# A change to a kernel

A Trainium2 kernel in raw Bass. Each change is traced through the code before it is run; then its result is given, and at the end why.

## The inputs

From the reference program:

~~~python
D_MODEL = 1024
BATCH = 1
SEQ = 256
DEPTH = 1
PLE_DIM = 256
DIFF_HEADS = 4
DIFF_HEAD_DIM = 64
DIFF_WIDTH = DIFF_HEADS * 2 * DIFF_HEAD_DIM
MOBA_HEADS = 8
MOBA_HEAD_DIM = 64
MOBA_WIDTH = MOBA_HEADS * MOBA_HEAD_DIM
MOBA_BLOCK = 256
MOBA_TOPK = 3
ROT_DIM = 16
ROPE_THETA = 500000.0
Q_CHUNK = 128
N_BRANCHES = 2
IN_COLS = 4 * DIFF_WIDTH + 4 * MOBA_WIDTH + N_BRANCHES * D_MODEL
EPS = 1e-6
SUBLN_EPS = 1e-5
D_MIX = D_MODEL
HEAD_DIM = 64
NSA_HEADS = 8
NSA_KV_HEADS = 2
NSA_WIDTH = NSA_HEADS * HEAD_DIM
KV_W = NSA_KV_HEADS * HEAD_DIM
CONV_GROUPS = 8
CONV_WIDTH = D_MIX - NSA_WIDTH
CONV_K = 3
CMP_BLK = 32
CMP_STRIDE = 16
SEL_BLK = 64
SEL_TOPN = 8
WINDOW = 512
Q_BLK = 64
FORCE_SCORE = 1e4
REL_BUCKETS = 32
REL_MAX_DIST = 128
PEER_HEADS = 8
PEER_NKEYS = 128
PEER_EXPERTS = PEER_NKEYS * PEER_NKEYS
PEER_QDIM = 128
PEER_TOPK = 16
PEER_CHUNK = 128
IN_COLS_2 = sum(IN_SIZES)
SPLIT_POINTS = tuple(int(v) for v in np.cumsum(IN_SIZES)[:-1])
def setup_inputs(seed=0):
    out = dict(first_inputs(seed))
    for name, value in second_inputs(seed + 1).items():
        if name != "x":
            out[name + "_2"] = value
    return out
def setup_inputs(seed=0):
    import zlib
    import numpy as np
    out = dict(_drawn_inputs(seed))
    spreads = {}
    factors = {'norm_g': 4.678,
     'lambda_k1': 6.171,
     'lambda_q2': 6.301,
     'lambda_k2': 2.765,
     'subln_g': 8.0,
     'ln_ffn_g_2': 4.019,
     'cmp_pe_k_2': 8.0,
     'cmp_pe_v_2': 3.416,
     'norm_attn_g_2': 4.507,
     'norm_conv_g_2': 4.831}
    for name, (base, spread) in spreads.items():
        noise = np.random.default_rng([zlib.crc32(name.encode()), seed]).standard_normal(out[name].shape)
        drawn = base * np.exp(spread * noise) if base else spread * noise
        out[name] = __import__('jax').numpy.asarray(drawn.astype(out[name].dtype))
    for name, factor in factors.items():
        out[name] = (out[name] * factor).astype(out[name].dtype)
    return out
~~~

## The kernel

This version passes the check below. Parts that the changes do not touch are left out, as marked.

~~~python
from contextlib import ExitStack
import numpy as np
import concourse.bass as bass
from concourse import mybir
F32 = mybir.dt.float32
F32R = mybir.dt.float32r
BF16 = mybir.dt.bfloat16
U32 = mybir.dt.uint32
ALU = mybir.AluOpType
ACT = mybir.ActivationFunctionType
AX = mybir.AxisListType.X
P = 128
T = 256
TT = T // P
D = 1024
KC = D // P
DH = 64
HEADS = 8
# ... lines 19 to 24 left out
EPS, SUBLN_EPS = 1e-6, 1e-5
# ... lines 26 to 34 left out
RING = 4
HSLOT = D // 2
TRI = P + T
# ... lines 38 to 41 left out
FIRST2 = [f"nq{b}" for b in range(4)] + ["kc", "vc", "ks", "kw", "nv", "gt"]
SLOTS_OF = {"dv": 4, "mv": 4, "nv": 2}
ROWS = {"dv": (4, 512, T), "mv": (4, 512, T), "nv": (2, T, T)}
def plan():
    steps = [("norm", 0), ("small",)]
    fill, mod = list(FILL1), list(range(24))
# ... lines 48 to 52 left out
    for p in range(8):
# ... lines 54 to 58 left out
        steps += [("proj", fill.pop(0))]
        steps.append(("pv", p))
# ... lines 61 to 68 stand in the diff
    steps += [("soft", 8), ("proj", fill.pop(0)), ("cmpt",)]
# ... lines 70 to 91 left out
STEPS, SLOTS = plan()
NSLOT = len(SLOTS)
SLOT_AT = {}
for _n, (_s, _i) in enumerate(SLOTS):
    SLOT_AT.setdefault(_s, _n)
SPLIT = {_n: _k for _k, _n in enumerate(n for n, (s, _) in enumerate(SLOTS) if s[0] not in ("ple", "cmpk", "cmpv"))}
NSPLIT = len(SPLIT)
SLOT_OF_SPLIT = {_k: _n for _n, _k in SPLIT.items()}
POOL_TILES = 48
QUADS = T // 4
COPY_LAG = 4
# ... lines 103 to 105 left out
PAR = {}
# ... lines 107 to 110 left out
    PAR[_name] = (_at, _at + _w)
    _at += _w
NPAR = _at
# ... lines 114 to 120 left out
def block_program(nc, x_t, p_t, params, consts, weights, c_rows, mods, w2k, w2v, pe, keys, u_t, v_rows, final_rows,
                  bias_dram, g_dram, out_t):
    with ExitStack() as ctx:
        def sb(name, shape, dt=F32):
            return ctx.enter_context(nc.sbuf_tensor(name, shape, dt))
        def sem(name):
            return ctx.enter_context(nc.semaphore(name))
        psum = ctx.enter_context(nc.psum_tensor("psum", [P, 8, 512], F32))
        arena = sb("arena", [P, P, T])
        ring = sb("ring", [P, RING, D])
        xres = sb("xres", [P, KC, T])
        w_hi = sb("w_hi", [P, 4, HSLOT], F32R)
        w_lo = sb("w_lo", [P, 4, HSLOT], F32R)
        h_hi = sb("h_hi", [P, KC, T], F32R)
        h_lo = sb("h_lo", [P, KC, T], F32R)
        s_sb = sb("s_sb", [P, TT * 2 * HEADS * NKEYS])
        par = sb("par", [P, NPAR])
        ident = sb("ident", [P, P])
        iota = sb("iota", [P, P])
        ones = sb("ones", [P, P])
        valid = sb("valid", [P, TT])
        mod = sb("mod", [P, 48])
        gm = sb("gm", [P, 2, KC])
        std = sb("std", [P, T])
        rstd = sb("rstd", [P, T])
        small = sb("small", [P, 64])
        nmax = sb("nmax", [P, 2, 4])
        sums = sb("sums", [P, 2, 4])
        rsum = sb("rsum", [P, 2, 4])
        gsig = sb("gsig", [P, TT, 24])
# ... lines 151 to 157 stand in the diff
            return arena[:, a, :] if n == 1 else arena[:, a:a + n, :]
        def flat(a, n):
            return arena[:, a:a + n, :].rearrange("p a b -> p (a b)")
        QK, RAW, DV, MV, SIL, SIG, OT = 0, 16, 32, 36, 40, 48, 64
        SC, PT, EX, SQ, MERGED, PLE, PTOK, TAB, MSK, REL = 72, 78, 88, 94, 102, 110, 118, 120, 122, 124
        SHEET, NQ, KS, KW, KCW, VCW, NV, CONV = 0, 16, 20, 21, 22, 25, 28, 30
        CSC, CPT, CBIAS, BD, H1, PROD = 42, 44, 46, 48, 50, 52
        QP = 112
# ... lines 166 to 172 stand in the diff
        best_v = blk(106).rearrange("p (i h k) -> p i h k", i=TT, h=HEADS)
# ... lines 174 to 179 left out
        rel_c = flat(REL, 4)[:, 0:TRI + 512]
# ... lines 181 to 192 left out
        def sc_of(p):
            return flat(SC + 3 * (p % 2), 3).rearrange("p (m c) -> p m c", m=2)
        def ex_of(p):
# ... lines 196 to 202 stand in the diff
        def cmp_of(k):
            return flat(P - 16 + 8 * k, 8).rearrange("p (h k a) -> p h k a", h=HEADS, k=TOPK)
# ... lines 205 to 229 left out
        def abuf(n):
            return psum[:, n % 2, 0:T]
# ... lines 232 to 238 left out
        sheet_in = sem("sheet_in")
# ... lines 240 to 246 left out
        rel_read = sem("rel_read")
        rel_done = sem("rel_done")
        a_done = sem("a_done")
        a_read = sem("a_read")
        v_done = sem("v_done")
        v_read = sem("v_read")
        mod_in = [sem(f"mod_in{i}") for i in range(2)]
        mod_done = sem("mod_done")
        mod_ready = sem("mod_ready")
# ... lines 256 to 259 left out
        half_used = sem("half_used")
        t_ready = sem("t_ready")
        th_done = sem("th_done")
        part_hi = sem("part_hi")
# ... lines 264 to 271 stand in the diff
        sin_done = sem("sin_done")
# ... lines 273 to 287 left out
        o_ready = sem("o_ready")
        x_ready = sem("x_ready")
# ... lines 290 to 334 left out
        a_order, v_order = [], []
# ... lines 336 to 342 stand in the diff
                a_order += [s + (j,) for j in range(TT)]
# ... lines 344 to 357 left out
            elif k == "mix":
                a_order += [s]
            if k == "merge":
# ... lines 361 to 373 stand in the diff
            return {"merge": (blk(OT + c), (sub_done, 3 * c + 3) if c < 4 else (o_ready, c - 3),
                              (a_done, filled("proj", "gb7"))),
# ... lines 376 to 415 left out
        first_2 = SPLIT[SLOT_AT[("proj", "nq0")]]
        WIDE = ("merge", "out1", "gate", "out2", "wq")
        def ahead(s):
            if s[0] == "soft":
                later = [x for x in STEPS[STEPS.index(s):] if x[0] == "proj"]
                return ahead(later[0]) if later else -1
            if s == ("scores", 9):
                return SPLIT[SLOT_AT[("proj", "cb0")]]
            if s == ("proj", "gt"):
                return SPLIT[SLOT_AT[s]]
# ... lines 426 to 437 stand in the diff
            def load_slot(n):
# ... lines 439 to 454 left out
            sp.dma_start(rel_c[0:33, :], consts[0:33, CST["rev"][0]:CST["fwd"][1]]).then_inc(small_in, 16)
            sp.dma_start(blk(PTOK, 2), p_t).then_inc(small_in, 16)
            sp.dma_start(c_act, c_rows).then_inc(small_in, 16)
            for n in range(2, RING):
# ... lines 459 to 465 stand in the diff
                    for w in range(2):
                        sp.dma_start(win_of(w)[:, 2, :], pe[w]).then_inc(cmp_in, 16)
                load_slot(n)
            def load_tile(src, base, s, n, waits):
# ... lines 470 to 505 left out
        def _(pe_):
# ... lines 507 to 510 left out
            def take_a(n):
                if n >= 2:
                    pe_.wait_ge(a_read, n - 1)
                return abuf(n)
            def take_v(n):
                if n >= 4:
                    pe_.wait_ge(v_read, n - 3)
                return vbuf(n)
            def mm(out, lhs, rhs, start, stop, **kw):
                return nc.tensor.matmul(out, lhs, rhs, start=start, stop=stop, **kw)
            def sum_squares(n, sq, chunks, ready):
                out = take_a(n)
                for c in range(chunks):
                    ready(c)
# ... lines 525 to 539 stand in the diff
                for c in range(chunks):
                    ready(c)
                    last = mm(out, w[:, width + c * P:width + c * P + P], rhs[:, c, :], c == 0, c == chunks - 1)
                last.then_inc(done, 1)
            def split_mms(out, half, at, rhs, first, last):
                w1, w0 = w_hi[:, half, at:at + P], w_lo[:, half, at:at + P]
                mm(out, w1, rhs[0], first, False)
                mm(out, w1, rhs[1], False, False)
                return mm(out, w0, rhs[0], False, last)
            def half_ready(k, b, low=None):
                pe_.wait_ge(hi_done, 2 * k + b + 1)
                who, value = low or ((lo0_done, lo1_done)[b], k + 1)
                pe_.wait_ge(who, value)
                return (2 * k + b) % 4
            def split_projection(n, k, ready, take=take_a, done=a_done):
                out = take(n)
                for b in range(2):
                    half = half_ready(k, b)
                    for c4 in range(4):
                        c = 4 * b + c4
# ... lines 560 to 565 stand in the diff
                pe_.wait_ge(a_read, filled("proj", rope_blocks[b]))
                out = take_v(VT[("rope", rope_blocks[b])])
                mm(out, perm, blk(RAW + b), True, True).then_inc(v_done, 1)
            pending = []
            for s in STEPS:
                kind = s[0]
# ... lines 572 to 598 stand in the diff
                    jobs, width, cols = ROWS[s[1]]
                    k0, slots = SPLIT[SLOT_AT[s]], SLOTS_OF.get(s[1], 1)
                    take, at, done = (take_v, VT, v_done) if jobs == 4 else (take_a, AT, a_done)
                    pe_.wait_ge(h_ready, 8 if jobs == 4 else 16)
                    out = [take(at[s + (j,)]) for j in range(jobs)]
                    each = HSLOT // width
                    for x in range(2 * slots):
                        half = half_ready(k0 + x // 2, x % 2)
                        for j in range(jobs):
# ... lines 608 to 616 left out
                            if x == 2 * slots - 1:
                                last.then_inc(done, 1)
                        if x < 2 * slots - 1:
# ... lines 620 to 626 stand in the diff
                            rope_turn(pending.pop(0))
                elif kind == "gates":
                    pe_.wait_ge(a_read, filled("proj", "gt"))
# ... lines 630 to 633 left out
                elif kind == "scores":
# ... lines 635 to 637 left out
                    if p < 8:
                        pe_.wait_ge(rope_done, 16)
                        pe_.wait_ge(v_read, VT[("proj", "mv", 3)] + 1)
                        base = QK if p < 4 else QK + 8
                        b = p % 4
# ... lines 643 to 649 stand in the diff
                    out = scb(p)
# ... lines 651 to 655 left out
                elif kind == "turn":
                    p = s[1]
                    pe_.wait_ge(probs_done, p + 1)
# ... lines 659 to 665 stand in the diff
                                                       ex_of(p)[:, m, c * P:c * P + P], ident[:, :])
# ... lines 667 to 717 left out
                elif kind in ("out1", "out2"):
                    for nb in range(KC):
                        split_projection(VT[s + (nb,)], SPLIT[SLOT_AT[s]] + nb, part_ready(kind), take_v, v_done)
                        if kind == "out2" and nb >= 2:
                            add_square(3, nb - 2)
                elif kind == "gate":
# ... lines 724 to 730 stand in the diff
                    pe_.wait_ge(a_read, filled("proj", ("kc", "vc")[which]))
# ... lines 732 to 738 left out
                elif kind in ("cmpk1", "cmpv1"):
# ... lines 740 to 751 left out
                    last.then_inc(a_done, 1)
# ... lines 753 to 758 stand in the diff
                                at = (i * 4 + r) * CMP_PAD
                                last = mm(psum[:, 6 + g, at:at + CMP_PAD], blk(NQ + r)[DH * g:DH * g + DH, P * i:P * i + P],
# ... lines 761 to 883 left out
        def _(act):
# ... lines 885 to 888 left out
            def square(src, dst, done):
                nc.scalar.activation(dst, src, ACT.Square).then_inc(done, 1)
# ... lines 891 to 920 left out
            def high_parts(kind, chunks):
                for c in chunks:
                    src, made, free = part_of(kind, c)
                    act.wait_ge(*made)
                    act.wait_ge(*free)
# ... lines 926 to 938 stand in the diff
                    for b in range(2):
# ... lines 940 to 942 left out
            for s in STEPS:
# ... lines 944 to 948 left out
                if kind in WIDE:
                    for j in range(KC):
# ... lines 951 to 953 left out
                        if kind == "gate":
                            act.wait_ge(v_read, VT[("merge", 2 * j + 1)] + 1)
                            empty(AT[s + (j,)], blk(SIG + j), ACT.Sigmoid)
# ... lines 957 to 963 stand in the diff
                    nc.scalar.activation(small[:, 2:4], small[:, 0:2], ACT.Exp).then_inc(cact_ready, 1)
                    nc.scalar.activation(c_act, c_act, ACT.Silu).then_inc(cact_ready, 1)
                elif kind == "norm":
                    k = s[1]
# ... lines 968 to 996 stand in the diff
                    act.wait_ge(a_done, AT[s] + 1)
                    nc.scalar.activation(gsig[:, :, :], abuf(AT[s]).rearrange("p (i n) -> p i n", i=TT)[:, :, 0:24],
# ... lines 999 to 1002 left out
                elif kind == "proj" and s[1] in ("kc", "vc"):
                    act.wait_ge(a_done, AT[s] + 1)
                    win = win_of(0 if s[1] == "kc" else 1)
                    for g in range(2):
                        src = abuf(AT[s])[DH * g:DH * g + DH, :]
# ... lines 1008 to 1040 left out
                elif kind == "pv":
                    p = s[1]
                    empty(AT[s], blk(OT + (p if p < 8 else 4 + (p - 9) // 2)))
                    if p < 4:
                        act.wait_ge(a_read, filled("pv", p))
                        act.wait_ge(a_done, filled("norm", 0, "ssq"))
# ... lines 1047 to 1053 stand in the diff
                        n = AT[s + (j,)]
                        act.wait_ge(a_done, n + 1)
                        nc.scalar.activation(flat(SQ + 2 * j, 2), psum[:, n % 2, :], ACT.Sqrt, scale=1.0 / P,
                                             bias=eps_c[:, 1:2]).then_inc(a_read, 1)
# ... lines 1058 to 1085 left out
                elif kind == "mix":
                    if s[1] == 0:
                        act.wait_ge(a_done, filled("gates"))
                        for b in range(4):
                            act.wait_ge(conv_done, b + 1)
# ... lines 1091 to 1097 stand in the diff
                elif kind == "route":
                    for n in range(2):
                        high_u(n, n, True)
                    for x in range(4):
                        i, first = x // 2, 4 * (x % 2)
# ... lines 1103 to 1192 left out
            for n in range(28, 48):
                high_v(n % 4, n, False)
                high_act(n % 4, n, None, False)
                if n < 32:
# ... lines 1197 to 1199 left out
                    nc.scalar.activation(x_rows[:, k // 2, half_of(k % 2)], psum[:, XBANKS[k], :], ACT.Copy).then_inc(xt_read, 1)
                if n in (40, 41):
                    b = n - 40
# ... lines 1203 to 1209 stand in the diff
                                     accum_out=small[:, 16 + k:17 + k]).then_inc(row_squared, 1)
# ... lines 1211 to 1214 left out
        def _(pool):
            def low(k, half, src, hi_value, done):
                pool.wait_ge(hi_done, hi_value)
                nc.gpsimd.tensor_tensor(w_lo[:, half, :], src, w_hi[:, half, :].bitcast(F32), ALU.subtract)\
                    .then_inc(done, 1)
            def load_mod(m):
                if m >= 2:
                    pool.wait_ge(mod_done, m - 1)
                pool.dma_start(flat(MODR[24 <= m < 40] + 4 * (m % 2), 4), mods[m]).then_inc(mod_in[m % 2], 16)
# ... lines 1224 to 1229 stand in the diff
                    k_lo += 1
                if kind in WIDE:
                    for j in range(KC):
                        while k_lo <= ahead_in(s, j):
                            src = ring[:, SLOT_OF_SPLIT[k_lo] % RING, HSLOT:D]
# ... lines 1235 to 1238 left out
                            load_mod(m)
# ... lines 1240 to 1255 stand in the diff
                    skew = bass.AP(bias_dram.tensor, bias_dram.offset + P - 1,
                                   [[HEADS * TRI - 1, P], [TRI, HEADS], [1, T]])
                    pool.dma_start(sheet, skew).then_inc(sheet_in, 16)
                elif kind == "ple":
                    pool.wait_ge(a_done, filled("pv", 7))
                    load_mod(24)
                    load_mod(25)
                elif kind == "proj" and s[1] in rope_blocks:
                    b = rope_blocks.index(s[1])
# ... lines 1265 to 1270 stand in the diff
                        pool.wait_ge(inv_done, p + 1)
                    else:
                        pool.wait_ge(gated_done, p - 7)
                    for m in range(2):
                        for i in range(TT):
                            cols = slice(0, P) if i == 0 else slice(P, TRI)
                            n = 2 * m + i
# ... lines 1278 to 1285 stand in the diff
                        pool.wait_ge(a_read, filled("proj", f"ch{b}"))
                        nc.gpsimd.tensor_tensor(blk(CONV + 4 + b), blk(CONV + 4 + b), blk(CONV + 8 + b), ALU.mult)\
# ... lines 1288 to 1316 left out
        def _(dve):
# ... lines 1318 to 1320 left out
            def inverse(std_value, ready):
                dve.wait_ge(a_read, std_value)
                v.reciprocal(rstd[:, :], std[:, :]).then_inc(rstd_ready, 1)
                dve.wait_ge(rstd_ready, ready)
# ... lines 1325 to 1328 left out
            def modulation(m):
                dve.wait_ge(mod_in[m % 2], 16 * (m // 2 + 1))
                dve.wait_ge(cact_ready, 2)
                if m:
                    dve.wait_ge(mod_done, m)
                v.tensor_tensor_reduce(junk, flat(MODR[24 <= m < 40] + 4 * (m % 2), 4), c_act, 1.0, pcol("b_mod", m),
                                       ALU.mult, ALU.add, mod[:, m:m + 1]).then_inc(mod_done, 1)
            def rope(b):
# ... lines 1337 to 1339 left out
                v.tensor_tensor(tmp, vbuf(n), sin_t, ALU.mult).then_inc(v_read, 1)
                dve.wait_ge(v_read, n + 1)
                dve.wait_ge(cos_done, b + 1)
# ... lines 1343 to 1348 stand in the diff
                while k_lo <= last:
                    low(2 * k_lo % 4, ring[:, SLOT_OF_SPLIT[k_lo] % RING, 0:HSLOT], 2 * k_lo + 1)
                    k_lo += 1
# ... lines 1352 to 1357 left out
            for s in STEPS:
# ... lines 1359 to 1365 left out
                if kind == "small":
# ... lines 1367 to 1372 left out
                    v.tensor_tensor(small[:, 4:5], small[:, 3:4], small[:, 2:3], ALU.subtract).then_inc(lam_step, 1)
                    dve.wait_ge(lam_step, 3)
                    v.tensor_scalar(small[:, 5:6], small[:, 4:5], -LAM_INIT, None, ALU.add).then_inc(lam_step, 1)
# ... lines 1376 to 1442 stand in the diff
                    lows(NSPLIT - 1)
# ... lines 1444 to 1453 left out
                elif kind == "scores":
                    p = s[1]
# ... lines 1456 to 1461 stand in the diff
                        v.scalar_tensor_tensor(sc, scb(p), SCALE, m3, ALU.mult, ALU.add).then_inc(masked_done, 1)
                    else:
                        if p == 8:
                            dve.wait_ge(sheet_in, 32)
                        j = (p - 8) // 2
                        bias = sheet[:, j:j + 5:4, :]
# ... lines 1468 to 1529 left out
                elif kind == "out1":
                    for nb in range(KC):
                        lows(ahead_in(s, nb))
                        n = VT[s + (nb,)]
                        dve.wait_ge(v_done, n + 1)
# ... lines 1535 to 1540 stand in the diff
                        v.tensor_tensor(blk(PLE + nb), blk(PLE + nb), blk(SIG + nb), ALU.mult).then_inc(ple_step, 1)
                        dve.wait_ge(ple_step, nb + 1)
                        v.tensor_tensor(blk(MERGED + nb), xres[:, nb, :], blk(PLE + nb), ALU.add).then_inc(x_ready, 1)
                        if nb < KC - 1:
                            modulation(32 + nb)
                elif kind == "cmps":
# ... lines 1547 to 1550 left out
                    for g in range(2):
                        src = psum[:, 6 + g, 0:T].rearrange("p (i c) -> p i c", i=TT)
# ... lines 1553 to 1587 left out
                elif kind == "mix":
                    j = s[1]
# ... lines 1590 to 1596 stand in the diff
                        v.scalar_tensor_tensor(o, o, g, rstd[:, :], ALU.mult, ALU.mult).then_inc(o_ready, 1)
# ... lines 1598 to 1793 left out
    for base in (0, DH):
# ... lines 1795 to 1818 left out
    at = np.cumsum([0, 512, 128, 128, 128, 128, 128, 128, 24, 512, 512, 512])
# ... lines 1820 to 1854 left out
        elif k in ("cmpk", "cmpv"):
# ... lines 1856 to 1868 left out
    par = np.zeros((P, NPAR), np.float32)
    rel = np.ones((33, 8), np.float32)
# ... lines 1871 to 1900 left out
    bias_dram = nc.dram_tensor("bias_rows", (P, HEADS, TRI), F32, kind="Internal").ap()
# ... lines 1902 to 1907 left out
~~~

## The check

Each version is built for the chip and then run in the instruction-level simulator with its race detector on. The run must end, and the outputs must be finite and agree with the reference within bounds. A version can fail by a data race, a semaphore race, a deadlock, NaN or inf, wrong values, a read of memory that it has not written, or a refusal by the build. The simulator fills memory that was never written with NaN and refuses most reads of bytes that still belong to an earlier tile. The race detector takes semaphore waits and drains, with what follows from them, as order. Queue order serves between TensorE's matmuls and transposes, except in the row-tile case below; on another engine it does not order a compute instruction's write after an earlier compute instruction's read, whatever the distance. It also counts as data races, when nothing orders them, two engines on one PSUM bank and 32-partition quadrant, reads included; two matmuls from different row tiles of one tiling mode into one bank and quadrant; and two Pool instructions in which different Q7 cores both read or both write the same 16 partitions, the cores being counted from each operand's start partition. A wait on an engine's compute instruction covers its earlier compute instructions. Most reads of SBUF or PSUM bytes last written under another tensor's name are refused, padding included.

## Change 1, to the kernel above

~~~diff
--- before.py
+++ after.py
@@ -61,8 +61,10 @@
         if p == 4:
             steps.append(("subln",))
     steps += [("subh", 3), ("ple",), ("merge",), ("out1",), ("gate",)]
-    steps += [("norm", 1), ("bias", 0), ("norm", 2), ("bias", 1)]
-    steps += [("proj", n) for n in FIRST2]
+    steps += [("norm", 2)]
+    later = {"nq1": [("x1", 0), ("mod", 39)], "nq2": [("x1", 1)], "nq3": [("x1", 2)], "kc": [("x1", 3)], "vc": [("x1", 4)]}
+    for n in FIRST2:
+        steps += [("proj", n)] + later.get(n, [])
     steps += [("scores", 8), ("gates",), ("scores", 9), ("cmpk",), ("cmpv",)]
     fill = list(FILL2)
     steps += [("proj", fill.pop(0)), ("cmpk1",), ("cmpv1",), ("proj", fill.pop(0)), ("cmps",)]
@@ -151,7 +153,7 @@
         cst1 = sb("cst1", [P, 3, 16])
         top_v = sb("top_v", [P, 2, HEADS, TOPK])
         gsum = sb("gsum", [P, 3, TT * HEADS])
-        eps_c = sb("eps_c", [P, 2])
+        eps_c = sb("eps_c", [P, 3])
         def pcol(name, a=0, n=1):
             return par[:, PAR[name][0] + a:PAR[name][0] + a + n]
         def blk(a, n=1):
@@ -166,7 +168,7 @@
         MODR = MERGED, PT + 6
         XT, GROW, LROW, DIAG, YG = 0, 8, 12, 16, 20
         GT = SQ + 7
-        NTMP = SQ
+        NTMP = {0: SQ, 2: OT, 3: SQ}
         top_f = psum[:, 6, 0:T].rearrange("p (m h k) -> p m h k", m=2, h=HEADS)
         top_v1 = psum[:, 7, 0:P].rearrange("p (h k) -> p h k", h=HEADS)
         top_i = blk(105).bitcast(U32).rearrange("p (m h k) -> p m h k", m=2, h=HEADS)
@@ -196,7 +198,8 @@
             return flat(EX + 3 * (p % 2), 3).rearrange("p (m c) -> p m c", m=2)
         def pt_of(p):
             return flat(PT + 3 * (p % 3), 3).rearrange("p (m c) -> p m c", m=2)
-        bias_rows = flat(SC, 12).rearrange("p (h j) -> p h j", h=HEADS)
+        bias_rows = flat(SC, 2)[0:HEADS, 0:TRI]
+        gain_sq, gain_both = small[:, 32:40], small[:, 40:48]
         def scores_of(i):
             n = 2 * HEADS * NKEYS
             return s_sb[:, n * i:n * i + n].rearrange("p (m h k) -> p m h k", m=2, h=HEADS)
@@ -264,8 +267,12 @@
         part_lo = sem("part_lo")
         x1_ready = sem("x1_ready")
         squared = sem("squared")
-        ssq1_done = sem("ssq1_done")
-        std1_ready = sem("std1_ready")
+        both_ssq = sem("both_ssq")
+        x1_ssq = sem("x1_ssq")
+        both_std = sem("both_std")
+        x1_std = sem("x1_std")
+        x1_rstd = sem("x1_rstd")
+        gain_step = sem("gain_step")
         rstd_ready = sem("rstd_ready")
         h_ready = sem("h_ready")
         cos_done = sem("cos_done")
@@ -336,7 +343,7 @@
         for s in STEPS:
             k = s[0]
             if k == "norm":
-                a_order += [s + ("ssq",)] if s[1] != 1 else []
+                a_order += [s + ("ssq",)] if s[1] != 2 else []
             elif k == "proj" and s[1] in ("dv", "mv"):
                 v_order += [s + (j,) for j in range(4)]
             elif k == "proj" and s[1] in ROWS:
@@ -361,13 +368,11 @@
                 v_order += [s + (j,) for j in range(2 * KC)]
             if k in ("out1", "out2"):
                 v_order += [s + (j,) for j in range(KC)]
-            if k == "bias":
-                v_order += [("bias_row", 4 * s[1] + j) for j in range(4)]
         AT = {s: n for n, s in enumerate(a_order)}
         rope_blocks = [n for n in FIRST1 if n[1] in "qk" and n[0] in "dm"]
         VT = {s: n for n, s in enumerate(v_order)}
         NA, NVB = len(a_order), len(v_order)
-        NORM_BASE = {0: 0, 1: 8, 2: 16, 3: 24}
+        NORM_BASE = {0: 0, 2: 8, 3: 16}
         def filled(*s):
             return AT[s] + 1
         def part_of(kind, c):
@@ -426,12 +431,12 @@
             if s[0] == "small":
                 return 1
             if s[0] == "norm":
-                return first_2 if s[1] == 2 else -1
+                return first_2 + 1 if s[1] == 2 else -1
             if s[0] == "proj":
                 return SPLIT[SLOT_AT[s]] + SLOTS_OF.get(s[1], 1)
             return -1
         def ahead_in(s, job):
-            return min(SPLIT[SLOT_AT[s]] + job + 1, first_2 - 1 if s[0] == "gate" else NSPLIT - 1)
+            return min(SPLIT[SLOT_AT[s]] + job + 1, NSPLIT - 1)
         block = ctx.enter_context(nc.Block())
         @block.sync
         def _(sp):
@@ -459,7 +464,7 @@
                 load_slot(n)
             first2 = SLOT_AT[("proj", "nq0")]
             for n in range(RING, NSLOT):
-                if n == first2:
+                if n == first2 + 2:
                     sp.wait_ge(x_ready, KC)
                     sp.dma_start(w2s[:, 0, :], w2k).then_inc(cmp_in, 16)
                     sp.dma_start(w2s[:, 1, :], w2v).then_inc(cmp_in, 16)
@@ -525,15 +530,16 @@
                     last = mm(out, ones[:, :], sq[:, c, :], c == 0, c == chunks - 1)
                 last.then_inc(a_done, 1)
             def add_square(k, c):
-                if k == 1:
+                if k == 2:
                     if c == 0:
                         pe_.wait_ge(pt_done, 8)
-                    out = psum[:, 6, 0:T]
+                        pe_.wait_ge(gain_step, 2)
+                    out, lhs = psum[:, 6, 0:T], gain_sq[:, c:c + 1].to_broadcast([P, P])
                 else:
                     n = AT[("norm", 3, "ssq")]
-                    out = take_a(n) if c == 0 else abuf(n)
+                    out, lhs = take_a(n) if c == 0 else abuf(n), ones[:, :]
                 pe_.wait_ge(squared, NORM_BASE[k] + c + 1)
-                return mm(out, ones[:, :], blk(SQ + c), c == 0, c == KC - 1)
+                return mm(out, lhs, blk(SQ + c), c == 0, c == KC - 1)
             def projection(n, slot, chunks, width, rhs, ready, take, done):
                 w = slot_ready(slot)
                 out = take(n)
@@ -560,6 +566,19 @@
                         ready(c)
                         last = split_mms(out, half, c4 * P, (h_hi[:, c, :], h_lo[:, c, :]), c == 0, c == KC - 1)
                     last.then_inc(done if b else half_used, 1)
+            def split_pair(n, k, ready, take=take_a, done=a_done):
+                outs = [take(n + j) for j in range(2)]
+                for b in range(2):
+                    for c4 in range(4):
+                        c = 4 * b + c4
+                        for j in range(2):
+                            if c4 == 0:
+                                half_ready(k + j, b)
+                            ready(c)
+                            last = split_mms(outs[j], (2 * (k + j) + b) % 4, c4 * P, (h_hi[:, c, :], h_lo[:, c, :]),
+                                             c == 0, c == KC - 1)
+                            if c4 == 3:
+                                last.then_inc(done if b else half_used, 1)
             def part_ready(kind):
                 return lambda c: pe_.wait_ge(part_lo, PART_BASE[kind] + c + 1)
             def rope_turn(b):
@@ -572,27 +591,24 @@
                 if kind == "small":
                     pe_.wait_ge(small_in, 16 * 10)
                     rel = par[0:33, PAR["rel"][0]:PAR["rel"][1]]
+                    mm(psum[0:HEADS, 6, 0:TRI], rel, rel_c[0:33, 0:TRI], True, True)
                     for n in range(CMP_N + 8):
                         at = TRI - 16 * (n - 8) - 31 + 272
                         last = mm(psum[:, 7, n * HEADS:(n + 1) * HEADS], rel_c[0:33, at:at + P], rel, True, True)
                     last.then_inc(rel_done, 1)
-                elif kind == "bias":
-                    rel = par[0:33, PAR["rel"][0]:PAR["rel"][1]]
-                    for hd in range(4 * s[1], 4 * s[1] + 4):
-                        n = VT[("bias_row", hd)]
-                        take_v(n)
-                        lhs = rel[:, hd:hd + 1].to_broadcast([33, P])
-                        mm(psum[:, 2 + n % 4, 0:TRI], lhs, rel_c[0:33, 0:TRI], True, True).then_inc(v_done, 1)
                 elif kind == "norm":
                     k = s[1]
                     pe_.wait_ge(const_set, 1)
-                    if k in (0, 2):
-                        sum_squares(AT[s + ("ssq",)], blk(SQ, 8), KC,
-                                    lambda c, k=k: pe_.wait_ge(squared, NORM_BASE[k] + c + 1))
+                    if k == 0:
+                        sum_squares(AT[s + ("ssq",)], blk(SQ, 8), KC, lambda c: pe_.wait_ge(squared, c + 1))
                     else:
                         for c in (6, 7):
                             last = add_square(k, c)
-                        last.then_inc(ssq1_done if k == 1 else a_done, 1)
+                        last.then_inc(both_ssq if k == 2 else a_done, 1)
+                    if k == 2:
+                        for c in range(KC):
+                            last = mm(psum[:, 7, 0:T], ones[:, :], blk(SQ + c), c == 0, c == KC - 1)
+                        last.then_inc(x1_ssq, 1)
                 elif kind == "proj" and s[1] in ROWS:
                     while pending:
                         rope_turn(pending.pop(0))
@@ -620,7 +636,10 @@
                             last.then_inc(half_used, 1)
                 elif kind == "proj":
                     base = 0 if s[1] in FIRST1 + FILL1 else 8
-                    split_projection(AT[s], SPLIT[SLOT_AT[s]], lambda c, base=base: pe_.wait_ge(h_ready, base + c + 1))
+                    if s[1] == "nq0":
+                        split_pair(AT[s], SPLIT[SLOT_AT[s]], lambda c: pe_.wait_ge(h_ready, 8 + c + 1))
+                    elif s[1] != "nq1":
+                        split_projection(AT[s], SPLIT[SLOT_AT[s]], lambda c, base=base: pe_.wait_ge(h_ready, base + c + 1))
                     if s[1] in rope_blocks:
                         pending.append(rope_blocks.index(s[1]))
                         if len(pending) > 1:
@@ -643,7 +662,7 @@
                         q, k = blk(base + b), blk(base + 4 + b)
                     else:
                         pe_.wait_ge(a_read, filled("proj", "kw"))
-                        pe_.wait_ge(v_read, VT[("bias_row", 7)] + 1)
+                        pe_.wait_ge(v_read, VT["out1", KC - 1] + 1)
                         q, k = blk(NQ + (p - 8) // 2), blk(KS if p % 2 == 0 else KW)
                     if p >= 2:
                         pe_.wait_ge(masked_done, p - 1)
@@ -659,7 +678,7 @@
                     if p:
                         pe_.wait_ge(pt_done, p if p < 8 else p + 1)
                     if p == 0:
-                        pe_.wait_ge(rel_read, 1)
+                        pe_.wait_ge(rel_read, 2)
                     for m in range(1 if p < 4 else 2):
                         for c in range(3):
                             last = nc.tensor.transpose(turned[:, m, c * P:c * P + P],
@@ -724,7 +743,7 @@
                     for nb in range(KC):
                         split_projection(AT[s + (nb,)], SPLIT[SLOT_AT[s]] + nb, part_ready(kind))
                         if nb >= 2:
-                            add_square(1, nb - 2)
+                            add_square(2, nb - 2)
                 elif kind in ("cmpk", "cmpv"):
                     which = 0 if kind == "cmpk" else 1
                     w1 = slot_ready(SLOT_AT[s])
@@ -753,6 +772,8 @@
                 elif kind == "cmps":
                     pe_.wait_ge(a_read, filled("cmpk", 1))
                     pe_.wait_ge(pt_done, 8)
+                    pe_.wait_ge(x1_std, 1)
+                    pe_.wait_ge(both_std, 1)
                     for g in range(2):
                         for i in range(TT):
                             for r in range(4):
@@ -926,13 +947,12 @@
                     nc.scalar.activation(h_hi[:, c, :], src, ACT.Copy).then_inc(part_hi, 1)
             def norm_square(k, c):
                 if k:
-                    act.wait_ge(*{1: (x_ready, c + 1), 2: (x1_ready, c + 1),
-                                  3: (v_read, VT[("out2", c)] + 1)}[k])
-                if k == 1 and c == 0:
+                    act.wait_ge(*{2: (x_ready, c + 1), 3: (v_read, VT[("out2", c)] + 1)}[k])
+                if k == 2 and c == 0:
                     act.wait_ge(sub_done, 12)
                 if k and c == 0:
-                    act.wait_ge(*{1: (a_done, filled("subln", 1)), 2: (ssq1_done, 1), 3: (a_done, filled("mix", 1))}[k])
-                square(xres[:, c, :] if k != 1 else blk(MERGED + c), blk(SQ + c), squared)
+                    act.wait_ge(a_done, filled(*{2: ("subln", 1), 3: ("mix", 1)}[k]))
+                square(xres[:, c, :] if k != 2 else blk(MERGED + c), blk(SQ + c), squared)
             def highs(last):
                 nonlocal k_hi
                 while k_hi <= last:
@@ -957,7 +977,7 @@
                         if kind == "wq":
                             empty(AT[s + (j,)], blk(QP + j))
                         if kind in ("gate", "out2") and j:
-                            norm_square(1 if kind == "gate" else 3, j - 1)
+                            norm_square(2 if kind == "gate" else 3, j - 1)
                 if kind == "small":
                     act.wait_ge(small_in, 16 * 10)
                     act.wait_ge(lam_step, 2)
@@ -968,29 +988,34 @@
                     if k == 0:
                         act.wait_ge(x_in, 32)
                         act.wait_ge(const_set, 2)
-                    for c in range(KC) if k in (0, 2) else (KC - 1,):
+                    for c in {0: range(KC), 2: (), 3: (KC - 1,)}[k]:
                         norm_square(k, c)
                     if k:
-                        act.wait_ge(rstd_ready, {1: 1, 2: 2, 3: 5}[k])
-                    if k == 1:
-                        act.wait_ge(ssq1_done, 1)
-                        nc.scalar.activation(std[:, :], psum[:, 6, 0:T], ACT.Sqrt, scale=1.0 / D, bias=eps_c[:, 0:1])\
-                            .then_inc(std1_ready, 1)
+                        act.wait_ge(rstd_ready, {2: 1, 3: 4}[k])
+                    if k == 2:
+                        nc.scalar.activation(small[:, 56:58], eps_c[:, 0:2], ACT.Sqrt)
+                        act.wait_ge(both_ssq, 1)
+                        nc.scalar.activation(std[:, :], psum[:, 6, 0:T], ACT.Sqrt, scale=1.0 / D, bias=eps_c[:, 2:3])\
+                            .then_inc(both_std, 1)
                     else:
                         empty(AT[s + ("ssq",)], std[:, :], ACT.Sqrt, scale=1.0 / D, bias=eps_c[:, 0:1])
                     highs(ahead(s))
-                    if k != 1:
-                        first = {0: 0, 2: 8, 3: 16}[k]
-                        for c in range(KC):
-                            act.wait_ge(t_ready, first + c + 1)
-                            if c == 0 and k:
-                                act.wait_ge(*((a_done, filled("gate", 7)) if k == 2 else (v_done, VT["out2", 7] + 1)))
-                            if k:
-                                sh = (0 if k == 2 else 24) + c
-                                nc.scalar.activation(h_hi[:, c, :], blk(NTMP + c), ACT.Identity,
-                                                     bias=mod[:, sh:sh + 1]).then_inc(th_done, 1)
-                            else:
-                                nc.scalar.activation(h_hi[:, c, :], blk(NTMP + c), ACT.Copy).then_inc(th_done, 1)
+                    first = {0: 0, 2: 8, 3: 16}[k]
+                    for c in range(KC):
+                        act.wait_ge(t_ready, first + c + 1)
+                        if c == 0 and k:
+                            act.wait_ge(*((a_done, filled("gate", 7)) if k == 2 else (v_done, VT["out2", 7] + 1)))
+                        t = blk(NTMP[k] + c)
+                        if k:
+                            sh = (0 if k == 2 else 24) + c
+                            nc.scalar.activation(h_hi[:, c, :], t, ACT.Identity, bias=mod[:, sh:sh + 1]).then_inc(th_done, 1)
+                        else:
+                            nc.scalar.activation(h_hi[:, c, :], t, ACT.Copy).then_inc(th_done, 1)
+                elif s == ("x1", 0):
+                    act.wait_ge(x1_ssq, 1)
+                    act.wait_ge(x_ready, KC)
+                    nc.scalar.activation(blk(PLE), psum[:, 7, 0:T], ACT.Sqrt, scale=1.0 / D, bias=eps_c[:, 0:1])\
+                        .then_inc(x1_std, 1)
                 elif kind == "proj" and s[1] in ("dv", "mv"):
                     pass
                 elif kind == "gates":
@@ -1047,7 +1072,7 @@
                         square(blk(OT + p), blk(SQ + p), osq_done)
                     if p > 8:
                         act.wait_ge(a_read, filled("pv", p))
-                        act.wait_ge(a_done, filled("norm", 2, "ssq"))
+                        act.wait_ge(x1_ssq, 1)
                         square(blk(OT + 4 + (p - 9) // 2), blk(SQ + 4 + (p - 9) // 2), osq_done)
                 elif kind == "subln":
                     for j in range(2):
@@ -1091,7 +1116,7 @@
                             square(blk(OT + b), blk(SQ + b), osq_done)
                     else:
                         high_parts("out2", range(4))
-                    act.wait_ge(rstd_ready, 3 + s[1])
+                    act.wait_ge(rstd_ready, 2 + s[1])
                     empty(AT[s], std[:, :], ACT.Sqrt, scale=1.0 / 512, bias=eps_c[:, 0:1])
                     if s[1]:
                         high_parts("out2", range(4, KC))
@@ -1203,7 +1228,7 @@
                     act.wait_ge(gate_row_done, b + 1)
                     nc.scalar.activation(gate_row[:, half_of(b)], psum[:, XBANKS[b], :], ACT.Copy).then_inc(gate_row_read, 1)
             act_tiles(48, P)
-            nc.scalar.activation(small[:, 60:62], eps_c[:, :], ACT.Sqrt)
+            nc.scalar.activation(small[:, 60:62], eps_c[:, 0:2], ACT.Sqrt)
             for k in range(4):
                 act.wait_ge(x3_ready, k + 1)
                 nc.scalar.activation(y_gated[:, k // 2, half_of(k % 2)], x_rows[:, k // 2, half_of(k % 2)], ACT.Square,
@@ -1224,6 +1249,11 @@
             k_lo = 0
             for s in STEPS:
                 kind = s[0]
+                if s == ("norm", 2):
+                    pool.wait_ge(x_ready, KC)
+                    pool.wait_ge(squared, 2 * KC - 1)
+                    m = blk(MERGED + KC - 1)
+                    nc.gpsimd.tensor_tensor(blk(SQ + KC - 1), m, m, ALU.mult).then_inc(squared, 1)
                 while k_lo <= ahead(s):
                     src = ring[:, SLOT_OF_SPLIT[k_lo] % RING, HSLOT:D]
                     low(k_lo, (2 * k_lo + 1) % 4, src, 2 * k_lo + 2, lo1_done)
@@ -1240,16 +1270,14 @@
                 elif kind == "small":
                     load_mod(0)
                     load_mod(1)
-                elif kind == "mod" and s[1] + 2 not in (24, 25, 48, 49):
+                elif kind == "mod" and s[1] + 2 not in (24, 25, 41, 48, 49):
                     load_mod(s[1] + 2)
                 elif s == ("scores", 9):
                     pool.wait_ge(x1_ready, KC)
+                    pool.wait_ge(t_ready, 2 * KC)
                     pool.wait_ge(squared, 2 * KC)
                     load_mod(40)
                     load_mod(41)
-                elif kind == "bias" and s[1]:
-                    pool.wait_ge(v_read, VT[("bias_row", 7)] + 1)
-                    pool.dma_start(bias_dram, bias_rows).then_inc(sheet_in, 16)
                 elif s == ("proj", "vc"):
                     pool.wait_ge(sheet_in, 16)
                     pool.wait_ge(turn_done, 8)
@@ -1265,6 +1293,10 @@
                     pool.wait_ge(small_in, 16 * 10)
                     pool.wait_ge(a_read, filled(*s))
                     nc.gpsimd.tensor_tensor(blk(QK + b), blk(RAW + b), cos_t, ALU.mult).then_inc(cos_done, 1)
+                    if s[1] == "dq1":
+                        pool.wait_ge(rel_read, 1)
+                        pool.dma_start(bias_dram.rearrange("p h j -> h p j"),
+                                       bias_rows.unsqueeze(1).to_broadcast([HEADS, P, TRI])).then_inc(sheet_in, 16)
                 elif kind == "soft" and s[1] >= 4:
                     p = s[1]
                     if p < 8:
@@ -1278,8 +1310,7 @@
                             e = ex_of(p)[:, m, cols]
                             last = nc.gpsimd.tensor_scalar(e, e, rsum[:, p % 2, n:n + 1], 1.0, ALU.mult, ALU.mult)
                     last.then_inc(probs_done, 1)
-                elif kind == "norm" and s[1] == 1:
-                    pool.wait_ge(x_ready, KC)
+                elif kind == "norm" and s[1] == 2:
                     nc.gpsimd.memset(blk(BD, 3), 0.0).then_inc(zero_set, 1)
                 elif kind == "conv":
                     for b in s[1:]:
@@ -1343,6 +1374,7 @@
                 v.tensor_tensor(blk(QK + b), blk(QK + b), tmp, ALU.add).then_inc(rope_done, 1)
             v.memset(ones[:, :], 1.0).then_inc(const_set, 1)
             v.memset(eps_c[:, 0:1], EPS)
+            v.memset(eps_c[:, 2:3], EPS * EPS)
             v.memset(eps_c[:, 1:2], SUBLN_EPS).then_inc(const_set, 1)
             def lows(last):
                 nonlocal k_lo
@@ -1376,67 +1408,64 @@
                     v.tensor_scalar(small[:, 6:7], pcol("subln_g"), 1.0 - LAM_INIT, None, ALU.mult).then_inc(lam_step, 1)
                     cb = s_sb[:, 1536:2048].rearrange("p (i h n) -> p i h n", i=TT, h=HEADS)
                     v.memset(s_sb[:, 1536:2048], NEG).then_inc(const_set, 1)
+                    fg = pcol("final_g", 0, KC)
+                    v.tensor_tensor(gain_sq, fg, fg, ALU.mult).then_inc(gain_step, 1)
+                    dve.wait_ge(gain_step, 1)
+                    v.tensor_scalar(gain_sq, gain_sq, EPS, None, ALU.add).then_inc(gain_step, 1)
                     dve.wait_ge(const_set, 3)
                     dve.wait_ge(rel_done, 1)
+                    v.tensor_copy(bias_rows, psum[0:HEADS, 6, 0:TRI]).then_inc(rel_read, 1)
                     for i in range(TT):
                         src = psum[:, 7, 8 * (1 - i) * HEADS:(8 * (1 - i) + CMP_N) * HEADS]
                         last = v.tensor_copy(cb[:, i, :, 0:CMP_N], src.rearrange("p (n h) -> p h n", h=HEADS))
                     last.then_inc(rel_read, 1)
-                elif kind == "bias":
-                    dve.wait_ge(mod_done, 39)
-                    for hd in range(4 * s[1], 4 * s[1] + 4):
-                        n = VT[("bias_row", hd)]
-                        dve.wait_ge(v_done, n + 1)
-                        v.tensor_copy(bias_rows[:, hd, :], psum[:, 2 + n % 4, 0:TRI]).then_inc(v_read, 1)
-                    if s[1]:
-                        modulation(39)
                 elif kind == "norm":
                     k = s[1]
                     if k == 0:
                         dve.wait_ge(x_in, 32)
-                    if k >= 2:
-                        dve.wait_ge(mod_done, (24, 48)[k - 2])
-                        at = (8, 32)[k - 2]
-                        v.scalar_tensor_tensor(gm[:, k - 2, :], mod[:, at:at + 8], 1.0,
-                                               pcol(("ln_mix_g", "ln_ffn_g")[k - 2], 0, 8), ALU.add, ALU.mult)\
+                    if k == 3:
+                        dve.wait_ge(mod_done, 48)
+                        v.scalar_tensor_tensor(gm[:, 1, :], mod[:, 32:40], 1.0, pcol("ln_ffn_g", 0, 8), ALU.add, ALU.mult)\
                             .then_inc(mod_ready, 1)
-                        dve.wait_ge(mod_ready, k - 1)
-                    if k == 1:
+                        dve.wait_ge(mod_ready, 3)
+                        dve.wait_ge(o_ready, 12)
+                    if k == 2:
                         dve.wait_ge(h_ready, 8)
                         dve.wait_ge(x_ready, 8)
                         dve.wait_ge(a_done, filled("gate", KC - 1))
-                    if k == 2:
-                        dve.wait_ge(x1_ready, 8)
-                    if k == 3:
-                        dve.wait_ge(o_ready, 12)
-                    if k == 1:
-                        dve.wait_ge(std1_ready, 1)
+                        dve.wait_ge(both_std, 1)
                         v.reciprocal(rstd[:, :], std[:, :]).then_inc(rstd_ready, 1)
                         dve.wait_ge(rstd_ready, 2)
                     else:
-                        inverse(filled(*s, "ssq"), {0: 1, 2: 3, 3: 6}[k])
+                        inverse(filled(*s, "ssq"), {0: 1, 3: 5}[k])
                         lows(ahead(s))
-                    if k == 1:
-                        for c in range(KC):
-                            v.scalar_tensor_tensor(xres[:, c, :], blk(MERGED + c), pcol("final_g", c), rstd[:, :],
-                                                   ALU.mult, ALU.mult).then_inc(x1_ready, 1)
-                        continue
                     first = {0: 0, 2: 8, 3: 16}[k]
                     for c in range(KC + 1):
                         if c < KC:
-                            t = blk(NTMP + c)
-                            gain = pcol("norm_g", c) if k == 0 else gm[:, k - 2, c:c + 1]
-                            v.scalar_tensor_tensor(t, xres[:, c, :], gain, rstd[:, :], ALU.mult, ALU.mult)\
+                            t = blk(NTMP[k] + c)
+                            gain = {0: pcol("norm_g", c), 2: gain_both[:, c:c + 1], 3: gm[:, 1, c:c + 1]}[k]
+                            src = blk(MERGED + c) if k == 2 else xres[:, c, :]
+                            v.scalar_tensor_tensor(t, src, gain, rstd[:, :], ALU.mult, ALU.mult)\
                                 .then_inc(t_ready, 1)
                         if c:
                             dve.wait_ge(th_done, first + c)
-                            t, hi, lo = blk(NTMP + c - 1), h_hi[:, c - 1, :].bitcast(F32), h_lo[:, c - 1, :]
+                            t, hi, lo = blk(NTMP[k] + c - 1), h_hi[:, c - 1, :].bitcast(F32), h_lo[:, c - 1, :]
                             if k:
                                 sh = (0 if k == 2 else 24) + c - 1
                                 v.scalar_tensor_tensor(lo, t, mod[:, sh:sh + 1], hi, ALU.add, ALU.subtract)\
                                     .then_inc(h_ready, 1)
                             else:
                                 v.tensor_tensor(lo, t, hi, ALU.subtract).then_inc(h_ready, 1)
+                        if c == 2:
+                            lows(ahead(s))
+                elif s == ("x1", 0):
+                    dve.wait_ge(x1_std, 1)
+                    v.reciprocal(blk(PLE + 1), blk(PLE)).then_inc(x1_rstd, 1)
+                    dve.wait_ge(x1_rstd, 1)
+                elif kind == "x1":
+                    for c in range(2 * s[1] - 2, 2 * s[1]):
+                        v.scalar_tensor_tensor(xres[:, c, :], blk(MERGED + c), pcol("final_g", c), blk(PLE + 1),
+                                               ALU.mult, ALU.mult).then_inc(x1_ready, 1)
                 elif kind == "mod":
                     modulation(s[1])
                 elif kind == "wq":
@@ -1456,6 +1485,8 @@
                     dve.wait_ge(scores_done, p + 1)
                     if p >= 2:
                         dve.wait_ge(exp_done, 4 * (p - 1))
+                    if p == 0:
+                        dve.wait_ge(sheet_in, 16)
                     sc = sc_of(p)
                     if p < 8:
                         m3 = bc(mask.unsqueeze(1), [P, 2, TRI])
@@ -1535,6 +1566,12 @@
                         v.tensor_tensor(xres[:, nb, :], vbuf(n), xres[:, nb, :], ALU.add).then_inc(v_read, 1)
                         modulation(24 + nb)
                 elif kind == "gate":
+                    dve.wait_ge(mod_done, 24)
+                    v.scalar_tensor_tensor(gm[:, 0, :], mod[:, 8:16], 1.0, pcol("ln_mix_g", 0, 8), ALU.add, ALU.mult)\
+                        .then_inc(mod_ready, 1)
+                    dve.wait_ge(mod_ready, 1)
+                    v.tensor_tensor(gain_both, gm[:, 0, :], pcol("final_g", 0, 8), ALU.mult).then_inc(mod_ready, 1)
+                    dve.wait_ge(mod_ready, 2)
                     for nb in range(KC):
                         lows(ahead_in(s, nb))
                         dve.wait_ge(a_read, filled(*s, nb))
@@ -1590,7 +1627,7 @@
                     if j:
                         low_parts("out2", range(4))
                         dve.wait_ge(o_ready, 8)
-                    inverse(filled(*s), 4 + j)
+                    inverse(filled(*s), 3 + j)
                     for c in range(4):
                         g = pcol(("conv_g", "attn_g")[j], c)
                         o = blk(OT + 4 * j + c)
~~~

### Trace

1. Hunks in order.
- plan: the norm 1 and bias steps go, ("norm",2) stays ahead of FIRST2; x1 0..4 and ("mod",39) enter among FIRST2.
- eps_c grows to 3 columns. NTMP becomes a table, with 2 at OT (64..71). bias_rows shrinks to 8 partitions of blocks 72..73. gain_sq and gain_both take small 32:48.
- Semaphores both_ssq, x1_ssq, both_std, x1_std, x1_rstd and gain_step are added. a_order drops the norm 2 ssq, v_order drops 8 bias rows, NORM_BASE is renumbered.
- ahead and ahead_in change near first_2. SP's cmp loads move two slots later.
- PE: weighted add_square on bank 6, plain sum on bank 7, split_pair for nq0/nq1, early bias matmul, new waits.
- ACT: norm 2 std from bank 6, x1 std into PLE, rstd_ready renumbered.
- Pool: last square, bias DMA at dq1, mod exclusions, BD memset moved.
- DVE: gains, the early bias copy, norm 2 from MERGED, x1 steps, sheet_in wait.

2. Does the fused norm keep the values? Old: x1 = M·g·r with r² = 1/(mean M² + e), then a norm of x1. Multiplying through by 1/r gives the root of mean(M²g²) + e(mean M² + e). That equals mean(M²(g²+e)) + e². gain_sq is g²+EPS and the bias column is `v.memset(eps_c[:, 2:3], EPS * EPS)`. The gain is gm·final_g. The values agree. The later residual needs x1 itself, which x1 1..4 write: c = 0,1; 2,3; 4,5; 6,7. All eight are covered.

3. The matmul with lhs `gain_sq[:, c:c+1].to_broadcast([P, P])` contracts over partitions, so row k is weighted by its own gain. The start flag is at c==0 in gate nb=2, the stop at c==7. Bank 6 is held by this group alone. PE waits `gain_step, 2`, and DVE waits gain_step 1 before the in-place add. eps_c column 2 is set before the second const_set increment, which ACT waits for. The operands are legal.

4. squared: ACT makes 8 in norm 0 and 7 in gate (j=1..7), so 15. Pool waits `squared, 2 * KC - 1` = 15, squares block 109 into block 101 and makes 16. Can two engines' increments race? Pool's comes only after all fifteen. ACT's next one follows its wait on both_ssq, for which PE waited on 16. That is ordered. Former readers of block 101 (norm 0 temporaries) are covered by x_ready from DVE.

5. Banks 6 and 7. Both sums follow `pt_done, 8`. Bank 7 is read by ACT after x1_ssq, bank 6 after both_ssq. The next printed writer, cmps, waits `x1_std, 1` and `both_std, 1`. At the start, the bias matmul fills [8,384] of bank 6 (1536 bytes) and DVE reads it after rel_done. Turn 0 waits rel_read 2, since DVE now increments twice. Removing the bias rows takes away v_read increments; scores 8 now waits for out1's last fill, the last user of banks 2..5. Eight entries fewer leaves n % 4 unchanged.

6. Bias DMA. Source: 8 partitions, a step-0 count of 128, then 384 elements; the destination is `p h j -> h p j`, each element named once. The Trainium skill's DMA page lets a source repeat and forbids only a repeated destination. There are 1024 runs of 1536 bytes, which is modest. Every p gets row h, as the old broadcast gave. Pool waits rel_read 1 before it. The next printed writer of block 72 is DVE scores 0, which waits `sheet_in, 16`. Pool issues the second sheet DMA only after turn_done 8, so the 16 cannot be met by it. Where rope's tmp and junk lie is left out.

7. MERGED now lives until x1 4. Its next writer is load_mod(40)/(41) in blocks 102..109. Would ("mod",39) start load 41 early? The list now excludes 41. At scores 9 Pool waits x1_ready 8, t_ready 16 and squared 16, covering the DVE x1 reads, the DVE norm reads, and the ACT and Pool squares. load_mod(41) needs mod_done 40, from modulation(39) earlier in DVE's order. Modulation 39's source, blocks 88..91, is EX; ACT's exp for scores 8 follows masked_done, after that DVE work.

8. The norm 2 temporary in OT. Old users were the merge parts. DVE waits `a_done` of gate 7, PE had waited part_lo, and low parts follow the high parts. The later ACT pv writes to OT+4.. depend on PE work that waited h_ready 16, hence both readers of t are done. ACT's c==0 wait guards h_hi, DVE's gate wait guards h_lo.

9. x1 buffers: ACT writes block 110 after `x_ready, KC`; DVE read that block before x_ready. DVE takes x1_std, writes 111, waits x1_rstd. xres is overwritten after x_ready 8 was waited in norm 2. Does DVE's later xres read in out2 have an order, now that its x1_ready wait is gone? Pool's load_mod(40) follows x1_ready 8 and DVE's modulation(40) waits mod_in, so the order travels through it. Whether w2s touches 110..111 is in left-out lines.

10. split_pair. nq0 and nq1 are adjacent in a_order, so take(n) and take(n+1) use both A banks; the second waits for gate 7's read. For b=0 half_used rises for nq0 then nq1; for b=1 a_done does likewise. Both orders match the single version's. All four halves are needed: gate 6 and gate 7 released theirs. ACT runs highs(first_2+1) before its th loop, DVE lows at c==2, Pool after its square; none waits for nq0. SP loads both slots before waiting x_ready at first2+2. The first loads reuse ring slots of gates 4 and 5. No cycle appears.

11. The chain ACT norm 2 waits both_ssq, PE waits squared 16, Pool needs only x_ready and 15 squares, and its square stands ahead of its low loop. That closes the deadlock question. rstd_ready counts: norm 0 → 1, norm 2 → 2, mix → 3 and 4, norm 3 → 5. ACT waits 1, 2, 3, 4 before rewriting std. mod_ready counts 1, 2 in gate and 3 in norm 3.

12. GT is block 101, read by both norm 2 sums. Writers after the gates work follow a later PE instruction; mix squares wait on gates' a_done and pv squares on x1_ssq. BD's memset at 48..50 still follows `pool.wait_ge(x_ready, KC)`, now at the top of norm 2.

13. Weighing: no printed line leads to a fault. The riskiest new access is the longer life of MERGED against load_mod(40), closed by `pool.wait_ge(t_ready, 2 * KC)` with the x1_ready and squared waits. What remains is unseen placement: small 32:48 and 56:58, blocks 72..73 early, and blocks 110..111 late. The forecast is a pass.

Verdict before the run: it passes the check (chance of passing: 77 in 100).

### Result

The version passed the check. It also gave the right result on a Trainium2 chip.

## Why change 1 passed

A near version deadlocked:

~~~text
DeadlockException: Deadlock detected!
simulate(): machine quiescent with 54 timeline(s) still parked — deadlock:
  core 0 I-10745: parked on SemWait { wait: SyncWait { sync_type: semaphore, id: 136, ant_name: Some("both_std"), wait_mode: sem_ge_imm, wait_value: Some(1), wait_reg: None }, receive_overhead_ns: 7 }
  core 0 I-297: parked on SemWait { wait: SyncWait { sync_type: semaphore, id: 124, ant_name: Some("lo0_done"), wait_mode: sem_ge_imm, wait_value: Some(74), wait_reg: None }, receive_overhead_ns: 0 }
[cut]
~~~

From that version to this one:

~~~diff
--- before.py
+++ after.py
@@ -1250,4 +1250,9 @@
             for s in STEPS:
                 kind = s[0]
+                if s == ("norm", 2):
+                    pool.wait_ge(x_ready, KC)
+                    pool.wait_ge(squared, 2 * KC - 1)
+                    m = blk(MERGED + KC - 1)
+                    nc.gpsimd.tensor_tensor(blk(SQ + KC - 1), m, m, ALU.mult).then_inc(squared, 1)
                 while k_lo <= ahead(s):
                     src = ring[:, SLOT_OF_SPLIT[k_lo] % RING, HSLOT:D]
@@ -1307,8 +1312,4 @@
                     last.then_inc(probs_done, 1)
                 elif kind == "norm" and s[1] == 2:
-                    pool.wait_ge(x_ready, KC)
-                    pool.wait_ge(squared, 2 * KC - 1)
-                    m = blk(MERGED + KC - 1)
-                    nc.gpsimd.tensor_tensor(blk(SQ + KC - 1), m, m, ALU.mult).then_inc(squared, 1)
                     nc.gpsimd.memset(blk(BD, 3), 0.0).then_inc(zero_set, 1)
                 elif kind == "conv":
~~~

The easiest break is the eighth square of the fused norm. PE's last `add_square` waits for `squared` 16. ACT supplies 8 in norm 0 and 7 in gate, and Pool supplies the sixteenth.

ACT in norm 2 waits for `both_ssq`, issues `both_std`, and only then runs `highs(ahead(s))`, with `ahead` now `first_2 + 1`. Gate's `ahead_in` appears to reach only `first_2`. Pool's low loop for the next slot waits on `hi_done`, `2 * k_lo + 2`, which those later highs supply.

Pool's square must therefore precede `while k_lo <= ahead(s):`. It does, and needs only `x_ready` and `squared` 15, both of which are reached by the end of gate.

In the near version the square followed that loop. Pool waited for ACT's highs, ACT for `both_ssq`, PE for `squared` 16, and that for Pool. The message fits: I-10745 parked on `both_std` 1 is likely DVE's wait in norm 2, since PE would be stuck before cmps. I-297 on `lo0_done` 74 is likely downstream, because DVE's lows come later still; its engine is not named.

The deciding rule comes from the code: an in-order engine must not wait for work that depends on its own later instruction. The printed part of the message fits the cycle but does not show Pool's, ACT's or PE's wait; the diff, which moves only Pool's square and its two waits, bears it out.

The trace in hindsight. The forecast was right. Step 11 decided it: "its square stands ahead of its low loop" is exactly what separates this version from the near one. Step 4 supplied the count 8 + 7 + 1 = 16, which recounts correctly.

Steps 6, 9 and 12 leaned partly on left-out lines: rope's temporaries, `w2s`, and the writers of block 101. Step 13 kept doubts on small 32:48 and 56:58, blocks 72..73 and blocks 110..111; the simulator pass with its race detector settles these for the check. It ranked the MERGED reload as riskiest; that order holds, but the near run shows the position of Pool's square was the tighter point.

To carry over. When one piece of a reduction moves to another in-order engine, and prefetch loops there wait on an engine that itself waits for that reduction, check that the piece is issued before the loop.
